# Two-layer mixer of S5, mLSTM, differential attention and memory cross-attention

A Trainium2 kernel in Tile, and a series of changes to it. Each change is traced through the code, then its result is given.

The large weights form one ordered `stream` of units: `do_load` brings a unit in by DMA, `do_split` makes an F32R high part on ScalarE and a low part on VectorE, and a loop such as `tok_group` or `chan_half` multiplies it on TensorE into PSUM tiles of tag `acc`. Most other work, such as norms, scans, attention, evacuation and transposes, sits in background generators, and each `used()` calls `bg_step`, which advances every live generator by its rate. Four gated branches are merged into `mg_t`, transposed into `th` and `tl`, and multiplied by `w_out`, followed by a norm and a residual. The framework orders accesses to each tile as the code issues them, so a generator must have issued its write before the unit that reads the tile is issued. Large operands share the slots of tag `b8`.

## The inputs

The reference program's inputs, by name, type and shape:

~~~text
x: float32 [1, 256, 2048]
mem: float32 [1, 256, 2048]
g_pre: float32 [2, 2048]
w_in: float32 [2, 2048, 21512]
s5_lam_re: float32 [2, 64, 64]
s5_lam_im: float32 [2, 64, 64]
s5_log_dt: float32 [2, 64]
s5_b_re: float32 [2, 64, 64, 16]
s5_b_im: float32 [2, 64, 64, 16]
s5_c_re: float32 [2, 64, 16, 64]
s5_c_im: float32 [2, 64, 16, 64]
s5_d: float32 [2, 1024]
s5_w_glu: float32 [2, 1024, 1024]
s5_b_glu: float32 [2, 1024]
ml_conv_w: float32 [2, 4, 2048]
ml_conv_b: float32 [2, 2048]
ml_b_i: float32 [2, 4]
ml_b_f: float32 [2, 4]
ml_norm_g: float32 [2, 1024]
da_lq1: float32 [2, 64]
da_lk1: float32 [2, 64]
da_lq2: float32 [2, 64]
da_lk2: float32 [2, 64]
da_subln_g: float32 [2, 128]
g_mem: float32 [2, 2048]
xa_w_kv: float32 [2, 2048, 2048]
w_branch: float32 [2, 4, 1024, 2048]
w_out: float32 [2, 2048, 2048]
g_post: float32 [2, 2048]
~~~

## The kernel

This version passes the check below. Parts that the changes do not touch are left out, as marked.

~~~python
import math
import numpy as np
import concourse.bass as bass
import concourse.tile as tile
from concourse import mybir
F32 = mybir.dt.float32
F32R = mybir.dt.float32r
I32 = mybir.dt.int32
AF = mybir.ActivationFunctionType
ALU = mybir.AluOpType
AX = mybir.AxisListType
PSUM = bass.MemoryType.PSUM
L = 2
D = 2048
EPS = 1e-6
MAGIC = 12582912.0
NEG = -1e30
LOG2E = 1.4426950408889634
LN2_HI = 0.693145751953125
LN2_LO = 1.42860682030941723212e-06
INV2PI = 1.0 / (2.0 * math.pi)
def _hi12(v):
    m, e = math.frexp(v)
    return math.ldexp(float(round(m * 4096)), e - 12)
# ... lines 25 to 28 left out
MLI, MLF, DAQ, DAK, DAV, DAZ, XAQ, XAZ, GATE = 7168, 7172, 7176, 8200, 9224, 10248, 11272, 12296, 13320
BRANCH_ORDER = (2, 1, 3, 0)
COLS = {}
# ... lines 32 to 37 left out
NCOL = _n
CONST = {}
# ... lines 40 to 44 left out
NCONST = _n
def constants():
    c = np.zeros((128, NCONST), np.float32)
    def put(name, a):
        s, e = CONST[name]
        c[:, s:e] = a.reshape(128, e - s)
# ... lines 51 to 66 left out
def tile_w(w):
    l, k, n = w.shape
    return np.ascontiguousarray(w.reshape(l, k // 256, 2, 128, n // 512, 512).transpose(0, 4, 1, 3, 2, 5))
def tile_c(w):
    l, k, n = w.shape
    return np.ascontiguousarray(w.reshape(l, k // 512, 4, 128, n // 256, 256).transpose(0, 4, 1, 3, 2, 5))
# ... lines 73 to 78 left out
GROUPS = in_groups()
GIDX = {c: i for i, c in enumerate(GROUPS)}
CHAN = (S5U, MLQ, MLK, XAQ, XAZ, S5Z)
# ... lines 82 to 97 left out
    def put(name, v):
        s, e = COLS[name]
        cols[:, :, s:e] = v
# ... lines 101 to 129 left out
INS = ("x", "mem", "mem_t", "w_in", "w_ch", "w_if", "w_k", "w_v", "w_br", "w_glu", "w_out", "cols", "s5_b", "s5_c", "lqk", "g_post", "consts")
LA = 3
def body(tc, x, mem, mem_t, w_in, w_ch, w_if, w_k, w_v, w_br, w_glu, w_out, cols, s5_b, s5_c, lqk, g_post, consts, out,
# ... lines 133 to 136 left out
    with ExitStack() as ctx:
        def pool(name, bufs, **kw):
            return ctx.enter_context(tc.tile_pool(name=name, bufs=bufs, **kw))
# ... lines 140 to 153 left out
        V, S, P = nc.vector, nc.scalar, nc.gpsimd
        cst = cp.tile([128, NCONST], F32, name="cst")
        def C(name, *shape):
            s, e = CONST[name]
            return cst[:, s:e]
# ... lines 159 to 161 left out
        kk = cp.tile([128, 4], F32, name="kk")
# ... lines 163 to 167 left out
        dummy = cp.tile([1, 2], F32, name="dummy")
        V.memset(dummy, 1.0)
        def act(out, in_, func, **kw):
            return S.activation(out=out, in_=in_, func=func, **kw)
        def tt(out, a, b, op):
            return V.tensor_tensor(out=out, in0=a, in1=b, op=op)
        def ts(out, a, s1, op0, s2=None, op1=None):
            if op1 is None:
                return V.tensor_scalar(out=out, in0=a, scalar1=s1, scalar2=None, op0=op0)
            return V.tensor_scalar(out=out, in0=a, scalar1=s1, scalar2=s2, op0=op0, op1=op1)
        def stt(out, a, s, b, op0, op1):
            return V.scalar_tensor_tensor(out=out, in0=a, scalar=s, in1=b, op0=op0, op1=op1)
        A_, M_, S_, X_ = ALU.add, ALU.mult, ALU.subtract, ALU.max
        def big(name):
            return b8.tile([128, 2048], F32, name=name, tag="b8")
        def bigr(name):
            t = b8.tile([128, 8, 256], F32R, name=name, tag="b8")
            return t
        def acc():
            return accp.tile([128, 512], F32, name="acc", tag="acc")
        def ps():
            return psp.tile([128, 512], F32, name="ps", tag="ps")
        def tap(name, ap):
            if name in taps:
                nc.sync.dma_start(out=taps[name], in_=ap)
        stream = []
        def add_units(ap, n):
            s = len(stream)
            for u in range(n):
                stream.append(ap[u])
            return s
        plan = []
        for l in range(depth):
# ... lines 201 to 203 left out
            for q in range(4):
                pl["k", q] = add_units(w_k[l, q], 4)
            def win(c0, l=l, pl=pl):
                pl["in", c0] = add_units(w_in[l, GIDX[c0]], 8)
            def wch(c0, l=l, pl=pl):
                for q in range(4):
                    pl["ch", c0, q] = add_units(w_ch[l, 4 * CHAN.index(c0) + q], 4)
# ... lines 211 to 220 left out
            wch(MLK)
            def phase(b, l=l, pl=pl):
                for n in range(4):
                    pl["in", GATE + b * D + n * 512] = add_units(w_in[l, GIDX[GATE + b * D + n * 512]], 8)
                    pl["br", b, n] = add_units(w_br[l, b, n], 4)
            phase(2)
            wch(XAQ)
            wch(XAZ)
            phase(1)
            wch(S5Z)
            phase(3)
            for g in range(2):
                pl["glu", g] = add_units(w_glu[l, g], 4)
            phase(0)
            for g in range(4):
                pl["out", g] = add_units(w_out[l, g], 8)
            plan.append(pl)
        NU = len(stream)
        raw, hl = {}, {}
        pos = {"load": 0, "split": 0, "use": 0}
        def shape3(i):
            ap = stream[i]
            return [128] + list(ap.shape[1:])
        def do_load(i):
            r = rawp.tile(shape3(i), F32, name="raw", tag="raw")
            nc.sync.dma_start(out=r, in_=stream[i])
            raw[i] = r
        def do_split(i):
            r = raw.pop(i)
            if i >= NU - 2:
                hlt = b8.tile([128, 2, 2, 512], F32R, name="whl", tag="b8")
                h, lo = hlt[:, 0], hlt[:, 1]
            else:
                h = whp.tile(shape3(i), F32R, name="wh", tag="wh")
                lo = wlp.tile(shape3(i), F32R, name="wl", tag="wl")
            for k in ((slice(0, 1), slice(1, None)) if i == 0 else (slice(None),)):
                S.copy(out=h[:, k], in_=r[:, k])
                tt(lo[:, k], r[:, k], h[:, k], S_)
            hl[i] = (h, lo)
        def ahead(i):
            while pos["load"] < min(NU, i + LA + 3) and pos["load"] < pos["split"] + 4:
                do_load(pos["load"])
                pos["load"] += 1
            while pos["split"] < min(NU, i + 1 + min(LA, max(0, (i - 1) // 2))):
                do_split(pos["split"])
                pos["split"] += 1
                if pos["load"] < min(NU, i + LA + 4):
                    do_load(pos["load"])
                    pos["load"] += 1
        bgs = []
        def bg_add(gen, rate=1.0, prio=1):
            b = {"g": gen, "rate": rate, "due": 0.0, "live": True, "prio": prio}
            bgs.append(b)
            bgs.sort(key=lambda e: e["prio"])
            return b
        def bg_one(b):
            if b["live"] and next(b["g"], "end") == "end":
                b["live"] = False
        def bg_step():
            for b in list(bgs):
                b["due"] += b["rate"]
                while b["live"] and b["due"] >= 1.0:
                    bg_one(b)
                    b["due"] -= 1.0
                if not b["live"] and b in bgs:
                    bgs.remove(b)
        def bg_finish(b):
            while b["live"]:
                bg_one(b)
            if b in bgs:
                bgs.remove(b)
        def use(i):
            assert i == pos["use"], (i, pos)
            ahead(i)
            r = hl.pop(i)
            return r
        def used():
            bg_step()
            pos["use"] += 1
        def mm3(o, ah, al, bh, bl, start, stop):
            nc.tensor.matmul(o, lhsT=ah, rhs=bh, start=start, stop=False, skip_group_check=True)
            nc.tensor.matmul(o, lhsT=ah, rhs=bl, start=False, stop=False, skip_group_check=True)
            nc.tensor.matmul(o, lhsT=al, rhs=bh, start=False, stop=stop, skip_group_check=True)
        def mmf(o, lhsT, rhs, start, stop):
            nc.tensor.matmul(o, lhsT=lhsT, rhs=rhs, start=start, stop=stop, skip_group_check=True)
        def tr(o, i):
            nc.tensor.transpose(o, i, ident)
        def tok_group(first, nu, ah, al):
            o = [acc(), acc()]
            for u in range(nu):
                wh, wl = use(first + u)
                for k in range(2):
                    kb = 2 * u + k
                    for t in range(2):
                        sl = slice(t * 128, t * 128 + 128)
                        mm3(o[t], ah(kb)[:, sl], al(kb)[:, sl], wh[:, k], wl[:, k],
                            u == 0 and k == 0, u == nu - 1 and k == 1)
                used()
            return o
        def tok_group_tail(first, nu, ah, al, fin):
            o = [acc(), acc()]
            ws = {}
            def part(u, t):
                sl = slice(t * 128, t * 128 + 128)
                for k in range(2):
                    kb = 2 * u + k
                    wh, wl = ws[u]
                    mm3(o[t], ah(kb)[:, sl], al(kb)[:, sl], wh[:, k], wl[:, k], kb == 0, kb == 2 * nu - 1)
            tail = LA + 2
            for u in range(nu - tail):
                ws[u] = use(first + u)
                for t in range(2):
                    part(u, t)
                used()
            for u in range(nu - tail, nu):
                ws[u] = use(first + u)
                part(u, 0)
                used()
            for t in range(2):
                for u in range(nu - tail, nu):
                    if t == 1:
                        part(u, t)
                fin(o, t)
        def chan_group(first, nu, ah, al):
            o = [acc(), acc()]
            for u in range(nu):
                wh, wl = use(first + u)
                for k in range(2):
                    kb = 2 * u + k
                    for m in range(4):
                        ms = slice(m * 128, m * 128 + 128)
                        mm3(o[m // 2][:, (m % 2) * 256:(m % 2) * 256 + 256], wh[:, k, ms], wl[:, k, ms],
                            ah(kb), al(kb), u == 0 and k == 0 and m % 2 == 0, u == nu - 1 and k == 1)
                used()
            return o
        def chan_half(first, nu, cat):
            o = [acc(), acc()]
            for u in range(nu):
                wh, wl = use(first + u)
                for k in range(4):
                    for m in range(2):
                        nc.tensor.matmul(o[m], lhsT=wh[:, k, m * 128:m * 128 + 128],
                                         rhs=cat(4 * u + k).rearrange("p a t -> p (a t)"),
                                         start=u == 0 and k == 0, stop=False, skip_group_check=True)
                for k in range(4):
                    for m in range(2):
                        nc.tensor.matmul(o[m][:, 0:256], lhsT=wl[:, k, m * 128:m * 128 + 128],
                                         rhs=cat(4 * u + k)[:, 0], start=False,
                                         stop=u == nu - 1 and k == 3, skip_group_check=True)
                used()
            return o
        def part_a(out, o):
            for m in range(2):
                act(out[:, m], o[m][:, 0:256], AF.Copy)
        def part_b(out, o):
            for m in range(2):
                tt(out[:, m], o[m][:, 256:512], out[:, m], A_)
        def pairs(name):
            return [b8.tile([128, 4, 2, 256], F32R, name=name, tag="b8") for _ in range(4)]
        def cat_of(ts_):
            return lambda kb: ts_[kb // 4][:, kb % 4]
        def part_of(ts_, i):
            return lambda kb: ts_[kb // 4][:, kb % 4, i]
        def rsqrt(out, ss, scale, n, eng=None):
            E = eng or V
            m = sm.tile([128, n], F32, name="rq", tag="sm")
            y = sm.tile([128, n], F32, name="ry", tag="sm")
            q = sm.tile([128, n], F32, name="rz", tag="sm")
            ts(m, ss, scale, M_, EPS, A_)
            V.tensor_scalar(out=q.bitcast(I32), in0=m.bitcast(I32), scalar1=1, scalar2=None,
                            op0=ALU.logical_shift_right)
            V.tensor_scalar(out=y.bitcast(I32), in0=q.bitcast(I32), scalar1=-1.0, scalar2=float(0x5F3759DF),
                            op0=M_, op1=A_)
            E.tensor_scalar(out=m, in0=m, scalar1=-0.5, scalar2=None, op0=M_)
            for i in range(3):
                if eng is None:
                    for c in range(n):
                        stt(q[:, c:c + 1], y[:, c:c + 1], m[:, c:c + 1], y[:, c:c + 1], M_, M_)
                    stt(out if i == 2 else y, q, 1.5, y, A_, M_)
                else:
                    E.tensor_tensor(out=q, in0=y, in1=y, op=M_)
                    E.tensor_tensor(out=q, in0=q, in1=m, op=M_)
                    E.tensor_scalar(out=q, in0=q, scalar1=1.5, scalar2=None, op0=A_)
                    E.tensor_tensor(out=out if i == 2 else y, in0=q, in1=y, op=M_)
        def mean_rs(src, rs, per=2):
            ss = sm.tile([128, 2], F32, name="ss", tag="sm")
            ssp = sm.tile([128, 2, 4], F32, name="ssq", tag="ssq", bufs=2)
            for t in range(2):
                for i in range(4):
                    jk = t2.tile([128, 512], F32, name="jk", tag="t2")
# ... lines 411 to 417 left out
        def norm_T(src, cl, gname, dst):
            rs = sm.tile([128, 2], F32, name="rs", tag="sm")
# ... lines 420 to 426 left out
        def scaled_T(src, cl, gname, dst):
# ... lines 428 to 437 left out
            def st_h(j):
                for i in range(2):
                    d = 2 * j + i
                    act(dst_h(d), held[j][:, i * 256:i * 256 + 256], AF.Identity, scale=cl[:, s + d:s + d + 1])
            def st_l(j):
                for i in range(2):
                    d = 2 * j + i
                    stt(dst_l(d), held[j][:, i * 256:i * 256 + 256], cl[:, s + d:s + d + 1],
                        dst_h(d), M_, S_)
            yield from ticks(8, 1, [(0, st_T), (1, st_h), (1, st_l)])
        def ticks(n, period, stages):
            starts = [i * period for i in range(n)] if isinstance(n, int) else n
            last = starts[-1] + max(o for o, _ in stages)
            for t in range(last + 1):
                for o, fn in sorted(stages, key=lambda e: -e[0]):
                    if t - o in starts:
                        fn(starts.index(t - o))
                yield
        def load_cols(l):
            c = sp.tile([128, NCOL], F32, name=f"cols{l}", tag=f"cols{l % 2}")
            nc.sync.dma_start(out=c, in_=cols[l])
            return c
        def mem_load(l):
            mt = [b8.tile([128, 8, 256], F32, name="memt", tag="b8") for _ in range(2)]
            def piece(j):
                d = 2 * j
                nc.sync.dma_start(out=mt[d // 8][:, d % 8:d % 8 + 2], in_=mem_t[:, d:d + 2])
            for j in range(5 if l == 0 else 8):
                piece(j)
                if l == 0 and j < 4:
                    do_load(pos["load"])
                    pos["load"] += 1
            return mt, piece
        def mem_T(l, cl, mt, piece):
            m = pairs("mhl")
            dst_h, dst_l = part_of(m, 0), part_of(m, 1)
            s, _ = COLS["g_mem"]
            def gen():
                for j in range(8):
                    if l == 0 and 0 < j < 4:
                        piece(j + 4)
                    for d in (2 * j, 2 * j + 1):
                        act(dst_h(d), mt[d // 8][:, d % 8], AF.Identity, scale=cl[:, s + d:s + d + 1])
                    for d in (2 * j, 2 * j + 1):
                        stt(dst_l(d), mt[d // 8][:, d % 8], cl[:, s + d:s + d + 1], dst_h(d), M_, S_)
                    yield
            return m, gen()
        def mem_stats():
            ssp = sm.tile([128, 2, 4], F32, name="ssq", tag="ssq", bufs=2)
            part = {}
            for _ in range(12):
                yield
            for n in range(10):
                if n < 8:
                    part[n] = t2.tile([128, 512], F32, name="mpart", tag="t2")
                    nc.sync.dma_start(out=part[n], in_=mem[(n % 2) * 128:(n % 2) * 128 + 128, (n // 2) * 512:(n // 2) * 512 + 512])
                if n > 1:
                    m = part.pop(n - 2)
                    act(m, m, AF.Square, accum_out=ssp[:, n % 2, (n - 2) // 2:(n - 2) // 2 + 1])
                yield
            ss = sm.tile([128, 2], F32, name="ss", tag="sm")
            V.tensor_reduce(out=ss, in_=ssp, axis=AX.X, op=A_)
            rsqrt(mrs, ss, 1.0 / D, 2, P)
            for _ in range(3):
                yield
            dg = t2.tile([128, 2, 128], F32, name="dg", tag="t2")
            for t in range(2):
                ts(dg[:, t], ident, mrs[:, t:t + 1], M_)
            yield
            yield
            yield
            p = ps()
            for t in range(2):
                mmf(p[:, t * 128:t * 128 + 128], ones2[:, 0:1].to_broadcast([128, 128]), dg[:, t], t == 0, True)
            yield
            act(mrb, p[:, 0:256], AF.Copy)
            yield
        def pcol(cl, name, i=0, rows=128):
            s = COLS[name][0] + i
            return cl[0:rows, s:s + 1]
# ... lines 518 to 546 left out
        def s5_prep(l, cl, st):
            ws = [t2.tile([128, 16, 32], F32, name=f"s5w{i}", tag="t2") for i in range(2)]
            keep = ("r", "phi", "ph", "plm", "fr", "fi")
            names = {}
            def T(n):
                if n in keep:
                    return sp.tile([128, 32], F32, name=f"s5{n}", tag=f"s{n}")
                i = names.setdefault(n, len(names))
                return ws[1][:, i] if i < 16 else ws[0][:, 7 + i - 16]
# ... lines 556 to 618 left out
        def s5_gen(l, cl, st):
            r, phi, ph, plm, fr, fi = (st[n] for n in ("r", "phi", "ph", "plm", "fr", "fi"))
            blk, e = {}, {}
            def bload(b):
                ct = t1.tile([128, 4, 2, 32], F32, name="ct", tag="ct", bufs=2)
                ub = t1.tile([128, 256], F32, name="ub", tag="ub", bufs=2)
# ... lines 625 to 627 left out
            def pload(c):
                rows = slice(32 * (c % 4), 32 * (c % 4) + 32)
                ur = t1.tile([96, 256], F32, name="ur", tag="ur", bufs=2)
                br = t1.tile([96, 2, 128], F32, name="br", tag="br", bufs=2)
# ... lines 632 to 634 left out
            def t_a(k):
                def f(i):
# ... lines 637 to 639 left out
                    rr = t1.tile([128, 256], F32, name="rr", tag="t1")
                    pp = t1.tile([128, 256], F32, name="pp", tag="t1")
# ... lines 642 to 645 left out
            def t_b(k):
                def f(i):
                    if k == 0:
                        e["nb"] = t2.tile([128, 2, 256], F32, name="nb", tag="tab", bufs=2)
# ... lines 650 to 657 left out
            def t_c(i):
                nb = e["nb"]
                ab = t2.tile([128, 2, 256], F32, name="ab", tag="tab", bufs=2)
# ... lines 661 to 664 left out
                if i % 2 == 0:
# ... lines 666 to 668 left out
                    q = t1.tile([128, 4, 2, 32], F32, name="cq", tag="t1")
# ... lines 670 to 676 left out
            def pair(k):
                def where(i):
                    c = 2 * i + k
                    return c, blk[c // 4], c % 4
                def tabs():
                    ab, nb = e["tab"]
                    return (ab[:, k].unsqueeze(1).to_broadcast([128, 2, 256]),
                            nb[:, k].unsqueeze(1).to_broadcast([128, 2, 256]))
                def f_h(i):
# ... lines 686 to 689 left out
                    us = t1.tile([96, 256], F32R, name="us", tag="us", bufs=1)
                    bs = t1.tile([96, 2, 128], F32R, name="bs", tag="bs", bufs=1)
# ... lines 692 to 694 left out
                def f_l(i):
                    ur, br = e.pop(("raw", 2 * i + k))
                    us, bs = e["us"], e["bs"]
                    tt(us[64:96], ur[64:96], us[64:96], S_)
                    tt(bs[32:64], br[32:64], bs[32:64], S_)
# ... lines 700 to 705 left out
                def f_rot(i):
                    cb, sb = tabs()
                    ta = t2.tile([128, 2, 256], F32, name="s5a", tag="s5", bufs=2)
                    tb = t2.tile([128, 2, 256], F32, name="s5b", tag="st", bufs=4)
# ... lines 710 to 720 left out
                def b_mul(i):
                    cb, sb = tabs()
                    e["tc"] = t2.tile([128, 2, 256], F32, name="s5c", tag="s5", bufs=2)
                    tt(e["ta"], e["tb"], cb, M_)
                    tt(e["tc"], e["tb"], sb, M_)
# ... lines 726 to 731 left out
                def c_mm(i):
# ... lines 733 to 735 left out
                    y = bk["y"] = psp.tile([128, 512], F32, name="yps", tag="yps", bufs=1)[:, 0:256]
# ... lines 737 to 755 left out
        def da_gen(l, cl, qT, kT, v, z, yh, yl):
            lam_init = 0.8 - 0.6 * math.exp(-0.3 * l)
            lqp = t2.tile([128, 8, 64], F32, name="lq", tag="t2")
# ... lines 759 to 762 left out
            e2 = sm.tile([128, 2], F32, name="e2", tag="sm")
            V.tensor_reduce(out=e2, in_=pr, axis=AX.X, op=A_)
            act(e2, e2, AF.Exp)
            nlam = sp.tile([128, 1], F32, name="nlam", tag="nlam")
            stt(nlam, e2[:, 1:2], -lam_init, e2[:, 0:1], A_, S_)
            gcol = sp.tile([128, 1], F32, name="dag", tag="dag")
# ... lines 769 to 782 left out
            def s_max(h):
                e = held[h]
                s = t3.tile([128, 2, 384], F32, name="das", tag="t3")
                mx = sm.tile([128, 4], F32, name="damx", tag="sm")
# ... lines 787 to 792 left out
            def s_exp(h):
                e = held[h]
                s, mx = e["s"], e["mx"]
                den = sm.tile([128, 4], F32, name="daden", tag="sm")
# ... lines 797 to 803 left out
            def s_mix(h):
                e = held[h]
                s, den = e["s"], e["den"]
                rd = sm.tile([128, 4], F32, name="dard", tag="sm")
                V.reciprocal(out=rd, in_=den)
                cf = sm.tile([128, 2], F32, name="dacf", tag="sm")
# ... lines 810 to 822 left out
            def a_cp(h):
                e = held[h]
                pT = t2.tile([128, 384], F32, name="dapT", tag="t2")
                act(pT, e["pt"], AF.Copy)
                e["pT"] = pT
# ... lines 828 to 836 left out
            def o_sq(h):
                e = held[h]
                y = t2.tile([128, 2, 128], F32, name="day", tag="t2")
                ss = sm.tile([128, 2], F32, name="dass", tag="sm")
# ... lines 841 to 845 left out
            def o_rs(h):
                e = held[h]
                ss = e["ss"]
                rsqrt(ss, ss, 1.0 / 128, 2, P)
                P.tensor_tensor(out=ss, in0=ss, in1=e["r2"][:, :, 0], op=M_)
            def o_y(h):
                e = held[h]
                y, ss, vs = e["y"], e["ss"], slice(h * 128, h * 128 + 128)
                for q in range(2):
                    stt(y[:, q], y[:, q], ss[:, q:q + 1], z[:, q, vs], M_, M_)
# ... lines 856 to 861 left out
            def y_h(h):
                act(yh[:, h], held[h]["py"], AF.Identity, scale=gcol)
            def y_l(h):
                stt(yl[:, h], held.pop(h)["py"], gcol, yh[:, h], M_, S_)
            yield from ticks(8, 7, [(0, s_mm), (1, s_max), (2, s_exp), (4, s_mix), (7, a_T), (8, a_cp), (10, o_mm),
                                    (11, o_sq), (12, o_rs), (15, o_y), (17, y_T), (18, y_h), (18, y_l)])
        def if_split(l, wif):
            r = t2.tile([128, 16, 8], F32, name="wifr", tag="t2")
# ... lines 870 to 879 left out
        def ml_rows(cl, wif, hb, lb, st):
# ... lines 881 to 890 left out
            w = [t2.tile([4, 2, 256], F32, name=f"mlw{i}", tag="t2") for i in range(2)]
# ... lines 892 to 894 left out
            R = t2.tile([128, 256], F32, name="mlR", tag="t2")
# ... lines 896 to 925 left out
            G = sp.tile([128, 2, 4], F32, name="mlG", tag="mlG")
            eam = sp.tile([128, 2, 4], F32, name="mleam", tag="mleam")
# ... lines 928 to 931 left out
        def ml_gen(l, cl, st, q8, k8, v, gate, yh, yl):
            G, eam = st["G"], st["eam"]
            hg = sp.tile([128, 8], F32, name="mlhg", tag="mlhg")
# ... lines 935 to 938 left out
            def r_load(h):
                pm = t2.tile([128, 256], F32, name="mlpm", tag="t2")
                nc.gpsimd.dma_start(out=pm, in_=rdr[h].partition_broadcast(128))
                held[h] = {"pm": pm}
# ... lines 943 to 949 left out
            def s_arg(h):
                e = held[h]
                pm = e["pm"]
                E = t2.tile([128, 384], F32, name="mlE", tag="t2")
# ... lines 954 to 957 left out
            def s_exp(h):
                act(held[h]["E"], held[h]["E"], AF.Exp)
            def s_mul(h):
                e = held[h]
                stt(e["E"], e["p"], 1.0 / 16, e["E"], M_, M_)
            def o_mm(h):
                E = held[h]["E"]
# ... lines 965 to 969 left out
            def o_den(h):
                e = held[h]
                rec = sm.tile([128, 2], F32, name="mlrec", tag="sm")
                dn = sm.tile([128, 2], F32, name="mldn", tag="sm")
# ... lines 974 to 979 left out
            def o_sq(h):
                e = held[h]
                y = t2.tile([128, 2, 256], F32, name="mly", tag="t2")
                ss = sm.tile([128, 2], F32, name="mlss", tag="sm")
# ... lines 984 to 986 left out
            def o_rs(h):
                e = held[h]
                rsqrt(e["ss"], e["ss"], 1.0 / 256, 2, P)
                P.tensor_tensor(out=e["ss"], in0=e["ss"], in1=e["rec"], op=M_)
            def o_y(h):
                e = held[h]
                for q in range(2):
                    stt(e["y"][:, q], e["pn"][q][:, 0:256], e["ss"][:, q:q + 1], gate[:, q, h * 256:h * 256 + 256], M_, M_)
# ... lines 995 to 1000 left out
            def y_h(h):
                for d in range(2):
                    act(yh[:, 2 * h + d], held[h]["py"][:, d], AF.Identity, scale=hg[:, 2 * h + d:2 * h + d + 1])
            def y_l(h):
                for d in range(2):
                    stt(yl[:, 2 * h + d], held[h]["py"][:, d], hg[:, 2 * h + d:2 * h + d + 1], yh[:, 2 * h + d], M_, S_)
# ... lines 1007 to 1012 left out
        def xa_gen(l, qT, kT, v, z, yh, yl):
# ... lines 1014 to 1020 left out
            def s_max(h):
                mx = sm.tile([128, 2], F32, name="xamx", tag="sm")
                V.tensor_reduce(out=mx, in_=held[h]["p"], axis=AX.X, op=X_)
                ts(mx, mx, -0.0625, M_)
                held[h]["mx"] = mx
            def s_exp(h):
                e = held[h]
                den = sm.tile([128, 2], F32, name="xaden", tag="sm")
                s = t2.tile([128, 2, 256], F32, name="xas", tag="t2")
# ... lines 1030 to 1032 left out
            def s_nrm(h):
                e = held[h]
                V.reciprocal(out=e["den"], in_=e["den"])
                for q in range(2):
                    ts(e["s"][:, q], e["s"][:, q], e["den"][:, q:q + 1], M_)
# ... lines 1038 to 1043 left out
            def a_cp(h):
                pT = t2.tile([128, 2, 256], F32, name="xapT", tag="t2")
                act(pT, held[h]["pt"], AF.Copy)
                held[h]["pT"] = pT
# ... lines 1048 to 1054 left out
            def y_f(h):
                y = t2.tile([128, 2, 256], F32, name="xay", tag="t2")
                tt(y, held[h]["po"], z[:, 2 * h:2 * h + 2], M_)
                held[h]["y"] = y
            def y_h(h):
                act(yh[:, 2 * h:2 * h + 2], held[h]["y"], AF.Copy)
            def y_l(h):
                tt(yl[:, 2 * h:2 * h + 2], held[h]["y"], yh[:, 2 * h:2 * h + 2], S_)
            yield from ticks(4, 8, [(0, s_mm), (1, s_max), (2, s_exp), (3, s_nrm), (8, a_T), (9, a_cp), (16, o_mm),
                                    (17, y_f), (18, y_h), (19, y_l)])
        xmid = dr.tile([256, D], F32, name="xmid")
        udr = dr.tile([8, 128, 256], F32, name="udr")
        ydr = dr.tile([8, 128, 256], F32, name="ydr")
        kdr = dr.tile([128, 2048], F32, name="kdr")
        vdr = dr.tile([128, 2048], F32, name="vdr")
        rdr = dr.tile([4, 256], F32, name="rdr")
        def seq(*fns):
            def g():
                for f in fns:
                    yield f()
            return g()
        def seq_gen(*gens):
            for g in gens:
                yield from g
        def evac(*fns):
            return bg_add(seq(*fns))
        def blk2(t):
            return t.rearrange("p (b t) -> p b t", b=2)
        cl = sp.tile([128, NCOL], F32, name="cols0", tag="cols0")
        mrs = sp.tile([128, 2], F32, name="mrs", tag="mrs")
        mrb = sp.tile([128, 256], F32, name="mrb", tag="mrb")
        ie = CONST["ident"][1]
        act(dummy, dummy, AF.Identity)
        nc.sync.dma_start(out=cl, in_=cols[0])
        mc, mgen = mem_T(0, cl, *mem_load(0))
        x_t = [big("x"), big("x")]
        def x_load():
            nc.sync.dma_start(out=cst[:, 0:ie], in_=consts[:, 0:ie])
            for _ in range(4):
                yield
            for i in range(4):
                for t in range(2):
                    sl = slice(i * 512, i * 512 + 512)
                    nc.sync.dma_start(out=x_t[t][:, sl], in_=x[t * 128:(t + 1) * 128, sl])
                    yield
            nc.sync.dma_start(out=cst[:, ie:], in_=consts[:, ie:])
        warm = t2.tile([128, 256], F32, name="warm", tag="t2")
        V.memset(warm, 0.0)
        def warmup(n):
            pw = ps()
            for _ in range(n):
                mmf(pw[:, 0:256], warm[:, 0:128], warm, True, True)
        warmup(6)
        next(mgen)
        bg_add(mgen)
        mst = bg_add(mem_stats())
        cl_n = mt_n = None
        for l in range(depth):
            pl = plan[l]
            last = l == depth - 1
            hc = pairs("hhl")
            mcat, mhb, mlb = cat_of(mc), part_of(mc, 0), part_of(mc, 1)
# ... lines 1117 to 1151 left out
            def u_evac(o, q):
                ut = t2.tile([128, 2, 256], F32, name="ut", tag="t2")
# ... lines 1154 to 1164 left out
            wif = b8.tile([128, 16, 128], F32R, name="wif", tag="b8")
# ... lines 1166 to 1168 left out
            def rope_gen(o, dst, g):
                r = []
                for t in range(2):
# ... lines 1172 to 1174 left out
                    a = t2.tile([128, 512], F32, name="ra", tag="t2")
                    b = t2.tile([128, 512], F32, name="rb", tag="t2")
# ... lines 1177 to 1212 left out
            mv = b8.tile([128, 2, 4, 272], F32, name="mlv", tag="b8")
            P.memset(mv[:, :, :, 256:258], 1.0)
            mg = big("mlg").rearrange("p (t d) -> p t d", t=2)
            def z_gen(o, g):
                zt = []
                for t in range(2):
                    zz = t2.tile([128, 512], F32, name="mlz", tag="t2")
# ... lines 1220 to 1226 left out
            for c0, dst, fn in ((MLV, mv, AF.Copy), (MLO, mg, AF.Tanh), (MLZ, None, None)):
                for g in range(2):
# ... lines 1229 to 1231 left out
                    else:
                        def ev(o=o, g=g, dst=dst, fn=fn):
                            for t in range(2):
                                if dst is mv:
# ... lines 1236 to 1241 left out
            def conv_gen(o, dst, off, q):
                def wc(j, blk):
                    return pcol(cl, "conv_w", 16 * j + blk)
                sm_ = t2.tile([128, 2, 256], F32, name="cs", tag="t2")
# ... lines 1246 to 1249 left out
                tmp = t2.tile([128, 2, 256], F32, name="cv", tag="t2")
# ... lines 1251 to 1274 left out
            def phase(b, y, last_cb=None, mid_cb=None):
                yhb, ylb = (lambda kb: y[0][:, kb]), (lambda kb: y[1][:, kb])
                def sig(o, gs):
                    for t in range(2):
                        gt = t2.tile([128, 512], F32, name="gt", tag="t2")
                        act(gt, o[t], AF.Tanh, scale=0.5)
                        gs.append(gt)
                def merge(o, gs, n, fst):
                    sl = slice(n * 512, n * 512 + 512)
                    for t in range(2):
                        if fst:
                            stt(mg_t[t][:, sl], gs[t], 1.0, o[t], A_, M_)
                        else:
                            stt(gs[t], gs[t], 1.0, o[t], A_, M_)
                            tt(mg_t[t][:, sl], mg_t[t][:, sl], gs[t], A_)
                for n in range(4):
                    gs = []
                    o = tok_group(pl["in", GATE + b * D + n * 512], 8, hb, lb)
                    evac(lambda o=o, gs=gs: sig(o, gs))
                    if mid_cb and n == 3:
                        mid_cb()
                    o = tok_group(pl["br", b, n], 4, yhb, ylb)
                    evac(lambda o=o, gs=gs, n=n, fst=first[0]: merge(o, gs, n, fst))
                    if last_cb:
                        last_cb(n)
                first[0] = False
# ... lines 1301 to 1303 left out
            def two(dst, q):
                return dst[:, 2 * q:2 * q + 2]
            def silu(dst, q):
                act(dst[:, 2 * q:2 * q + 2], dst[:, 2 * q:2 * q + 2], AF.Silu)
# ... lines 1308 to 1331 left out
            hb_glu = sp.tile([128, 8], F32, name="hb_glu", tag="hb_glu")
# ... lines 1333 to 1342 left out
                def g_h(b):
                    act(gh[:, 2 * b:2 * b + 2], ys[:, 2 * b:2 * b + 2], AF.Copy)
                def g_l(b):
                    tt(gl[:, 2 * b:2 * b + 2], ys[:, 2 * b:2 * b + 2], gh[:, 2 * b:2 * b + 2], S_)
                def g_m(b):
                    stt(ys[:, 2 * b:2 * b + 2], ys[:, 2 * b:2 * b + 2], 0.5, sz[:, 2 * b:2 * b + 2], M_, M_)
                yield from ticks(4, 1, [(0, g_h), (1, g_l), (2, g_m)])
            def s5_cb(n):
                if n == 1:
                    bg_finish(s5b)
                    s5t["bg"] = bg_add(glu_in())
# ... lines 1354 to 1357 left out
            def glu_out(o, g):
                sgs = {}
                def s_a(m):
                    if m % 2 == 0:
                        sgs[m // 2] = t2.tile([128, 2, 256], F32, name="sg", tag="t2")
                    act(sgs[m // 2][:, m % 2], o[m // 2][:, (m % 2) * 256:(m % 2) * 256 + 256], AF.Tanh,
                        scale=0.5, bias=hb_glu[:, 4 * g + m:4 * g + m + 1])
                def two(fn):
                    return lambda i: fn(i, slice(4 * g + 2 * i, 4 * g + 2 * i + 2))
                yield from ticks(2, 1, [
                    (0, lambda i: (s_a(2 * i), s_a(2 * i + 1))),
                    (1, two(lambda i, sl: stt(sgs[i], sgs[i], 1.0, ys[:, sl], A_, M_))),
                    (2, two(lambda i, sl: act(ys5[0][:, sl], sgs[i], AF.Copy))),
                    (3, two(lambda i, sl: tt(ys5[1][:, sl], sgs[i], ys5[0][:, sl], S_)))])
            for g in range(2):
                o = chan_group(pl["glu", g], 4, lambda kb: gh[:, kb], lambda kb: gl[:, kb])
                bg_add(glu_out(o, g))
            th = [None, None]
            tl = [None, None]
            def merged_V(n):
                if n % 2 == 0:
                    th[n // 2] = bigr("th")
                    tl[n // 2] = bigr("tl")
                d = (4 * n) % 8
                yield
                yield
                for t in range(2):
                    mt = t2.tile([128, 4, 128], F32, name="mgT", tag="t2")
                    src = mg_t[t][:, n * 512:n * 512 + 512].rearrange("p (k j c) -> p k j c", k=4, j=4)
                    for q in range(4):
                        for j in range(4):
                            V.transpose(mt[32 * j:32 * j + 32, :, 32 * q:32 * q + 32], src[32 * q:32 * q + 32, :, j])
                        yield
                    o = slice(t * 128, t * 128 + 128)
                    act(th[n // 2][:, d:d + 4, o], mt, AF.Copy, scale=0.5)
                    yield
                    stt(tl[n // 2][:, d:d + 4, o], mt, 0.5, th[n // 2][:, d:d + 4, o], M_, S_)
            def merged_T(n):
                if n % 2 == 0:
                    th[n // 2] = bigr("th")
                    tl[n // 2] = bigr("tl")
                yield
                yield
                held = {}
                def m_T(i):
                    p = ps()
                    for k in range(2):
                        d = 4 * n + 2 * i + k
                        for t in range(2):
                            tr(p[:, k * 256 + t * 128:k * 256 + t * 128 + 128], mg_t[t][:, d * 128:d * 128 + 128])
                    held[i] = blk2(p)
                def m_h(i):
                    d = (4 * n + 2 * i) % 8
                    act(th[n // 2][:, d:d + 2], held[i], AF.Copy, scale=0.5)
                def m_l(i):
                    d = (4 * n + 2 * i) % 8
                    stt(tl[n // 2][:, d:d + 2], held[i], 0.5, th[n // 2][:, d:d + 2], M_, S_)
                yield from ticks(2, 1, [(0, m_T), (1, m_h), (1, m_l)])
            def next_mem():
                nonlocal cl_n, mt_n
                cl_n = load_cols(l + 1)
                mt_n = mem_load(l + 1)
            phase(0, ys5, lambda n: bg_add((merged_V if n < 3 else merged_T)(n)), None if last else next_mem)
            if not last:
                mc, mgen = mem_T(l + 1, cl_n, *mt_n)
                mgb = bg_add(mgen)
            gp = big("gp")
            nc.gpsimd.dma_start(out=gp, in_=g_post[l].partition_broadcast(128))
            o_t = [big("o"), big("o")]
            ssp = sp.tile([128, 2, 4], F32, name="ssp", tag="ssp")
            xr = []
            xsrc = x if l == 0 else xmid
            def o_evac(o, n, t):
                sl = slice(n * 512, n * 512 + 512)
                jk = t2.tile([128, 512], F32, name="jk", tag="t2")
                act(jk, o[t], AF.Square, accum_out=ssp[:, t, n:n + 1])
                tt(o_t[t][:, sl], o[t], gp[:, sl], M_)
            def o_gen(o):
                for t in range(2):
                    o_evac(o, 3, t)
                yield
                ss = sm.tile([128, 2], F32, name="pss", tag="sm")
                V.tensor_reduce(out=ss, in_=ssp, axis=AX.X, op=A_)
                rsqrt(ss, ss, 1.0 / D, 2, P)
                for _ in range(3):
                    yield
                for i in range(4):
                    sl = slice(i * 512, i * 512 + 512)
                    for t in range(2):
                        stt(o_t[t][:, sl], o_t[t][:, sl], ss[:, t:t + 1], xr[t][:, sl], M_, A_)
                    yield
                for t in range(2):
                    nc.gpsimd.dma_start(out=xmid[t * 128:(t + 1) * 128], in_=o_t[t])
            def o_fin(t):
                ss = sm.tile([128, 1], F32, name="pss", tag="sm")
                V.tensor_reduce(out=ss, in_=ssp[:, t], axis=AX.X, op=A_)
                rs = sm.tile([128, 1], F32, name="prs", tag="sm")
                rsqrt(rs, ss, 1.0 / D, 1)
                for i in range(4):
                    sl = slice(i * 512, i * 512 + 512)
                    stt(o_t[t][:, sl], o_t[t][:, sl], rs, xr[t][:, sl], M_, A_)
                    nc.sync.dma_start(out=out[t * 128:(t + 1) * 128, sl], in_=o_t[t][:, sl])
            def thb(kb):
                return th[kb // 8][:, kb % 8]
            def tlb(kb):
                return tl[kb // 8][:, kb % 8]
            for n in range(4):
                if n == 3:
                    if not last:
                        bg_finish(mgb)
                    for t in range(2):
                        xr.append(big("xr"))
                        nc.sync.dma_start(out=xr[t], in_=xsrc[t * 128:(t + 1) * 128])
                    if last:
                        pass
                if n < 3 or not last:
                    o = tok_group(pl["out", n], 8, thb, tlb)
                    if n < 3:
                        evac(lambda o=o, n=n: [o_evac(o, n, t) for t in range(2)])
                    else:
                        tail = o_gen(o)
                else:
                    o = tok_group_tail(pl["out", n], 8, thb, tlb, lambda o, t: (o_evac(o, 3, t), o_fin(t)))
            x_t = o_t
            if not last:
                cl = cl_n
_OUT = ((1, 256, 2048), "float32")
def kernel(**inputs):
    import concourse.bacc as _bacc
    from concourse.bass_utils import run_bass_kernel_spmd as _run
    arr = layout(inputs)
    nc = _bacc.Bacc("TRN2", target_bir_lowering=False, num_devices=1, dynamic_dma_scratch_size=4096)
    arrays, args = {}, {}
    for name in INS:
        a = np.ascontiguousarray(arr[name])
        arrays[f"in_{name}"] = a
        args[name] = nc.dram_tensor(f"in_{name}", a.shape, mybir.dt.from_np(a.dtype), kind="ExternalInput").ap()
    o = nc.dram_tensor("out_0_dram", _OUT[0], F32, kind="ExternalOutput").ap()
# ... lines 1496 to 1502 left out
~~~

## The check

Each version is built for the chip and then run in the instruction-level simulator with its race detector on. The run must end, and the outputs must be finite and agree with the reference within bounds. A version can fail by a data race (a PSUM bank conflict among them), a semaphore race, a deadlock, NaN or inf, wrong values, a read of memory that it has not written, or a refusal by the build. The simulator fills memory that was never written with NaN and refuses most reads of bytes that still belong to an earlier tile. Tile gives a tile its slot at its first write; tiles of one tag take their slots in the order in which the code first writes them, while other ready work may be reordered; a deadlock over slots is found when the kernel is built.

## Change 1, to the kernel above

This one passes the check and is taken as given; a later change starts from it.

~~~diff
--- before.py
+++ after.py
@@ -232,8 +232,8 @@
             for g in range(2):
                 pl["glu", g] = add_units(w_glu[l, g], 4)
             phase(0)
-            for g in range(4):
-                pl["out", g] = add_units(w_out[l, g], 8)
+            for g, a, b in ((0, 0, 6), (1, 0, 6), (0, 6, 8), (1, 6, 8), (2, 0, 8), (3, 0, 8)):
+                pl["out", g, a] = add_units(w_out[l, g, a:b], b - a)
             plan.append(pl)
         NU = len(stream)
         raw, hl = {}, {}
@@ -317,6 +317,20 @@
                             u == 0 and k == 0, u == nu - 1 and k == 1)
                 used()
             return o
+        def tok_two(firsts, nu, cut, ah, al, done):
+            o = [[acc(), acc()] for _ in range(2)]
+            for g, a, b in ((0, 0, cut), (1, 0, cut), (0, cut, nu), (1, cut, nu)):
+                for u in range(a, b):
+                    wh, wl = use(firsts[g, a] + u - a)
+                    for k in range(2):
+                        kb = 2 * u + k
+                        for t in range(2):
+                            sl = slice(t * 128, t * 128 + 128)
+                            mm3(o[g][t], ah(kb)[:, sl], al(kb)[:, sl], wh[:, k], wl[:, k],
+                                kb == 0, kb == 2 * nu - 1)
+                    if u == nu - 1:
+                        done(o[g], g)
+                    used()
         def tok_group_tail(first, nu, ah, al, fin):
             o = [acc(), acc()]
             ws = {}
@@ -1387,37 +1401,17 @@
                     for q in range(4):
                         for j in range(4):
                             V.transpose(mt[32 * j:32 * j + 32, :, 32 * q:32 * q + 32], src[32 * q:32 * q + 32, :, j])
-                        yield
+                        if q < 3:
+                            yield
                     o = slice(t * 128, t * 128 + 128)
                     act(th[n // 2][:, d:d + 4, o], mt, AF.Copy, scale=0.5)
                     yield
                     stt(tl[n // 2][:, d:d + 4, o], mt, 0.5, th[n // 2][:, d:d + 4, o], M_, S_)
-            def merged_T(n):
-                if n % 2 == 0:
-                    th[n // 2] = bigr("th")
-                    tl[n // 2] = bigr("tl")
-                yield
-                yield
-                held = {}
-                def m_T(i):
-                    p = ps()
-                    for k in range(2):
-                        d = 4 * n + 2 * i + k
-                        for t in range(2):
-                            tr(p[:, k * 256 + t * 128:k * 256 + t * 128 + 128], mg_t[t][:, d * 128:d * 128 + 128])
-                    held[i] = blk2(p)
-                def m_h(i):
-                    d = (4 * n + 2 * i) % 8
-                    act(th[n // 2][:, d:d + 2], held[i], AF.Copy, scale=0.5)
-                def m_l(i):
-                    d = (4 * n + 2 * i) % 8
-                    stt(tl[n // 2][:, d:d + 2], held[i], 0.5, th[n // 2][:, d:d + 2], M_, S_)
-                yield from ticks(2, 1, [(0, m_T), (1, m_h), (1, m_l)])
             def next_mem():
                 nonlocal cl_n, mt_n
                 cl_n = load_cols(l + 1)
                 mt_n = mem_load(l + 1)
-            phase(0, ys5, lambda n: bg_add((merged_V if n < 3 else merged_T)(n)), None if last else next_mem)
+            phase(0, ys5, lambda n: bg_add(merged_V(n)), None if last else next_mem)
             if not last:
                 mc, mgen = mem_T(l + 1, cl_n, *mt_n)
                 mgb = bg_add(mgen)
@@ -1461,7 +1455,9 @@
                 return th[kb // 8][:, kb % 8]
             def tlb(kb):
                 return tl[kb // 8][:, kb % 8]
-            for n in range(4):
+            tok_two({(g, a): pl["out", g, a] for g in range(2) for a in (0, 6)}, 8, 6, thb, tlb,
+                    lambda o, n: evac(lambda: [o_evac(o, n, t) for t in range(2)]))
+            for n in range(2, 4):
                 if n == 3:
                     if not last:
                         bg_finish(mgb)
@@ -1471,13 +1467,13 @@
                     if last:
                         pass
                 if n < 3 or not last:
-                    o = tok_group(pl["out", n], 8, thb, tlb)
+                    o = tok_group(pl["out", n, 0], 8, thb, tlb)
                     if n < 3:
                         evac(lambda o=o, n=n: [o_evac(o, n, t) for t in range(2)])
                     else:
                         tail = o_gen(o)
                 else:
-                    o = tok_group_tail(pl["out", n], 8, thb, tlb, lambda o, t: (o_evac(o, 3, t), o_fin(t)))
+                    o = tok_group_tail(pl["out", n, 0], 8, thb, tlb, lambda o, t: (o_evac(o, 3, t), o_fin(t)))
             x_t = o_t
             if not last:
                 cl = cl_n
~~~

## Change 2, on top of change 1

~~~diff
--- before.py
+++ after.py
@@ -1401,8 +1401,7 @@
                     for q in range(4):
                         for j in range(4):
                             V.transpose(mt[32 * j:32 * j + 32, :, 32 * q:32 * q + 32], src[32 * q:32 * q + 32, :, j])
-                        if q < 3:
-                            yield
+                        yield
                     o = slice(t * 128, t * 128 + 128)
                     act(th[n // 2][:, d:d + 4, o], mt, AF.Copy, scale=0.5)
                     yield
~~~

The change makes `merged_V` yield after every `q`, including the last, so each call takes two more background steps. Two things are to be checked: whether the last `tl` write of `merged_V(3)` is issued before `tok_two` reads unit 6 of group 0, and whether `merged_V(2)` finishes before units 4 and 5 of group 0 are read.

`last_cb(3)` adds `merged_V(3)` after the last branch unit of `phase(0)`, and each later `used()` advances it one step, its `rate` being 1.0. Steps 1 and 2 are the leading yields. Steps 3 to 6 transpose t = 0, 7 writes `th`, and 8 writes `tl` and starts t = 1. Steps 9 to 11 finish those transposes, 12 writes `th`, 13 writes `tl`. `tok_two` runs units 0 to 5 of group 0 and 0 to 5 of group 1 before unit 6 of group 0, which is twelve `used()` calls. Step 13 is still outstanding.

`merged_V(2)` is added before the 8 gate and 4 branch units of n = 3, so 12 of its 13 steps are done when `phase(0)` ends. The last comes in the `used()` of unit 0, ahead of units 4 and 5.

Unit 6 starts at `kb` = 12, which `tlb` maps to `tl[1][:, 4]`. Columns 0:128 come from step 8. For t = 1 the third matmul of `mm3` reads columns 128:256, which step 13 has not written. Those bytes of the `b8` slot still belong to an earlier tile, so the read is refused.

Verdict: it reads memory that it has not written, or goes out of bounds.

Result: the version read memory that it had not written, or went out of bounds.

~~~text
RuntimeError: Attempt to read data for sbuf tensor tl_11759 (id: 1970) accessed memory that's potentially conflicting with
  - gl_10254 (line 184, 
~~~

## Change 3, to the kernel above

~~~diff
--- before.py
+++ after.py
@@ -357,16 +357,21 @@
             o = [acc(), acc()]
             for u in range(nu):
                 wh, wl = use(first + u)
-                for k in range(4):
-                    for m in range(2):
-                        nc.tensor.matmul(o[m], lhsT=wh[:, k, m * 128:m * 128 + 128],
-                                         rhs=cat(4 * u + k).rearrange("p a t -> p (a t)"),
-                                         start=u == 0 and k == 0, stop=False, skip_group_check=True)
-                for k in range(4):
-                    for m in range(2):
-                        nc.tensor.matmul(o[m][:, 0:256], lhsT=wl[:, k, m * 128:m * 128 + 128],
-                                         rhs=cat(4 * u + k)[:, 0], start=False,
-                                         stop=u == nu - 1 and k == 3, skip_group_check=True)
+                def long(last, u=u, wh=wh):
+                    for k in range(4):
+                        for m in range(2):
+                            nc.tensor.matmul(o[m], lhsT=wh[:, k, m * 128:m * 128 + 128],
+                                             rhs=cat(4 * u + k).rearrange("p a t -> p (a t)"),
+                                             start=u == 0 and k == 0, stop=last and k == 3, skip_group_check=True)
+                def short(last, u=u, wl=wl):
+                    for k in range(4):
+                        for m in range(2):
+                            nc.tensor.matmul(o[m][:, 0:256], lhsT=wl[:, k, m * 128:m * 128 + 128],
+                                             rhs=cat(4 * u + k)[:, 0], start=False, stop=last and k == 3,
+                                             skip_group_check=True)
+                ops = (long, short) if u % 2 == 0 else (short, long)
+                ops[0](False)
+                ops[1](u == nu - 1)
                 used()
             return o
         def part_a(out, o):
@@ -476,11 +481,12 @@
                 for j in range(8):
                     if l == 0 and 0 < j < 4:
                         piece(j + 4)
-                    for d in (2 * j, 2 * j + 1):
-                        act(dst_h(d), mt[d // 8][:, d % 8], AF.Identity, scale=cl[:, s + d:s + d + 1])
-                    for d in (2 * j, 2 * j + 1):
-                        stt(dst_l(d), mt[d // 8][:, d % 8], cl[:, s + d:s + d + 1], dst_h(d), M_, S_)
-                    yield
+                    for ds in (((0,), (1,)) if l == 0 and j == 0 else ((2 * j, 2 * j + 1),)):
+                        for d in ds:
+                            act(dst_h(d), mt[d // 8][:, d % 8], AF.Identity, scale=cl[:, s + d:s + d + 1])
+                        for d in ds:
+                            stt(dst_l(d), mt[d // 8][:, d % 8], cl[:, s + d:s + d + 1], dst_h(d), M_, S_)
+                        yield
             return m, gen()
         def mem_stats():
             ssp = sm.tile([128, 2, 4], F32, name="ssq", tag="ssq", bufs=2)
~~~

The change alternates the order of the `wh` and `wl` matmuls by unit in `chan_half`, and splits the first step of layer 0's `mem_T` into two, one block each. Two things are to be checked: whether the first matmul into each `o[m]` carries `start` and covers every column used later, and whether each block of `mhl` is written before the unit that reads it.

In `chan_half` unit 0 is even, so `long` goes first. Its matmuls with k = 0 carry `start` for m = 0 and m = 1, and their `rhs` flattens two parts of 256 columns, so all 512 columns of `o[m]` are covered. `short` only adds to columns 0:256 afterwards. With 4 units the last is odd and `long` closes it with `stop`. This place holds.

`mem_T` now yields after block 0 alone when `l == 0 and j == 0`. The setup still calls `next(mgen)` once before `bg_add(mgen)`, and further steps come from `bg_step` inside `used()`, after a unit's matmuls. When unit 0 is issued, one step has run and only block 0 of `mhl` exists.

The stream opens with memory projections: the `w_k` units are added before `win` and `wch` are even defined. A unit covers more than one block: `kb = 2 * u + k` gives 0 and 1 for unit 0, and `cat(4 * u + k)` gives 0 to 3. So unit 0 reads block 1 of the first `mhl` tile, while the step that writes it is issued only in the following `used()`. The read meets bytes that were never written.

Verdict: it reads memory that it has not written, or goes out of bounds.

Result: the version read memory that it had not written, or went out of bounds.

~~~text
RuntimeError: Attempt to read data for sbuf tensor mhl_129 (id: 18) accessed memory that's uninitialized
~~~

## Change 4, to the kernel above

~~~diff
--- before.py
+++ after.py
@@ -357,16 +357,21 @@
             o = [acc(), acc()]
             for u in range(nu):
                 wh, wl = use(first + u)
-                for k in range(4):
-                    for m in range(2):
-                        nc.tensor.matmul(o[m], lhsT=wh[:, k, m * 128:m * 128 + 128],
-                                         rhs=cat(4 * u + k).rearrange("p a t -> p (a t)"),
-                                         start=u == 0 and k == 0, stop=False, skip_group_check=True)
-                for k in range(4):
-                    for m in range(2):
-                        nc.tensor.matmul(o[m][:, 0:256], lhsT=wl[:, k, m * 128:m * 128 + 128],
-                                         rhs=cat(4 * u + k)[:, 0], start=False,
-                                         stop=u == nu - 1 and k == 3, skip_group_check=True)
+                def long(last, u=u, wh=wh):
+                    for k in range(4):
+                        for m in range(2):
+                            nc.tensor.matmul(o[m], lhsT=wh[:, k, m * 128:m * 128 + 128],
+                                             rhs=cat(4 * u + k).rearrange("p a t -> p (a t)"),
+                                             start=u == 0 and k == 0, stop=last and k == 3, skip_group_check=True)
+                def short(last, u=u, wl=wl):
+                    for k in range(4):
+                        for m in range(2):
+                            nc.tensor.matmul(o[m][:, 0:256], lhsT=wl[:, k, m * 128:m * 128 + 128],
+                                             rhs=cat(4 * u + k)[:, 0], start=False, stop=last and k == 3,
+                                             skip_group_check=True)
+                ops = (long, short) if u % 2 == 0 else (short, long)
+                ops[0](False)
+                ops[1](u == nu - 1)
                 used()
             return o
         def part_a(out, o):
~~~

The change puts the two matmul passes of `chan_half` into `long` and `short` and swaps their order on odd units. Two things are to be checked: whether the first matmul into each `o[m]` is still the full-width one with `start` set, and whether `stop` falls on the last matmul into each `o[m]` for the `nu` in use.

For u = 0 the test `u % 2 == 0` selects `(long, short)`. The first matmul into each `o[m]` is therefore `long` with k = 0, where `start=u == 0 and k == 0` is true. Its `rhs` is `cat(0)` flattened from 2 by 256 to 512 columns, the full width of the `[128, 512]` accumulator, which is one PSUM bank. The Trainium skill's PSUM page says that such a matmul clears the bank's written bits and overwrites, and that later ones without the flag add where the bit is set. `short` follows on columns 0:256, already set, and on unit 1 `short` may go first because unit 0 has set every column.

`w_k` and `w_ch` add 4 units per group, and the assertion in `use` ties a loop to that count. The last unit is u = 3, which is odd, so `ops[1]` is `long` and receives True. `stop` falls on k = 3 for m = 0 and m = 1, the last matmul into each `o[m]`, across all 512 columns.

`do_split` issues both `h` and `lo` before `use` returns, so `short` going first reads a written `wl`. The same products are summed in another order.

Verdict: it passes the check.

Result: the version passed the check.

## Change 5, on top of change 4

This one passes the check and is taken as given; some later changes start from it.

~~~diff
--- before.py
+++ after.py
@@ -253,9 +253,11 @@
             else:
                 h = whp.tile(shape3(i), F32R, name="wh", tag="wh")
                 lo = wlp.tile(shape3(i), F32R, name="wl", tag="wl")
-            for k in ((slice(0, 1), slice(1, None)) if i == 0 else (slice(None),)):
+            for k in ((slice(0, 1), slice(1, None)) if i < 2 else (slice(None),)):
                 S.copy(out=h[:, k], in_=r[:, k])
                 tt(lo[:, k], r[:, k], h[:, k], S_)
+                if i == 0 and k.start == 0:
+                    next(mgen)
             hl[i] = (h, lo)
         def ahead(i):
             while pos["load"] < min(NU, i + LA + 3) and pos["load"] < pos["split"] + 4:
@@ -311,6 +313,13 @@
                 wh, wl = use(first + u)
                 for k in range(2):
                     kb = 2 * u + k
+                    if first + u < 2:
+                        for a, b in ((ah, wh), (al, wh), (ah, wl)):
+                            for t in range(2):
+                                nc.tensor.matmul(o[t], lhsT=a(kb)[:, t * 128:t * 128 + 128], rhs=b[:, k],
+                                                 start=kb == 0 and a is ah and b is wh, stop=False,
+                                                 skip_group_check=True)
+                        continue
                     for t in range(2):
                         sl = slice(t * 128, t * 128 + 128)
                         mm3(o[t], ah(kb)[:, sl], al(kb)[:, sl], wh[:, k], wl[:, k],
@@ -481,11 +490,12 @@
                 for j in range(8):
                     if l == 0 and 0 < j < 4:
                         piece(j + 4)
-                    for d in (2 * j, 2 * j + 1):
-                        act(dst_h(d), mt[d // 8][:, d % 8], AF.Identity, scale=cl[:, s + d:s + d + 1])
-                    for d in (2 * j, 2 * j + 1):
-                        stt(dst_l(d), mt[d // 8][:, d % 8], cl[:, s + d:s + d + 1], dst_h(d), M_, S_)
-                    yield
+                    for ds in (((0,), (1,)) if l == 0 and j == 0 else ((2 * j, 2 * j + 1),)):
+                        for d in ds:
+                            act(dst_h(d), mt[d // 8][:, d % 8], AF.Identity, scale=cl[:, s + d:s + d + 1])
+                        for d in ds:
+                            stt(dst_l(d), mt[d // 8][:, d % 8], cl[:, s + d:s + d + 1], dst_h(d), M_, S_)
+                        yield
             return m, gen()
         def mem_stats():
             ssp = sm.tile([128, 2, 4], F32, name="ssq", tag="ssq", bufs=2)
@@ -1089,11 +1099,14 @@
         mrs = sp.tile([128, 2], F32, name="mrs", tag="mrs")
         mrb = sp.tile([128, 256], F32, name="mrb", tag="mrb")
         ie = CONST["ident"][1]
+        gs_, ge_ = COLS["g_mem"]
+        nc.scalar.dma_start(out=cl[:, gs_:ge_], in_=cols[0][:, gs_:ge_])
+        mc, mgen = mem_T(0, cl, *mem_load(0))
         act(dummy, dummy, AF.Identity)
-        nc.sync.dma_start(out=cl, in_=cols[0])
-        mc, mgen = mem_T(0, cl, *mem_load(0))
         x_t = [big("x"), big("x")]
         def x_load():
+            for a, b in ((0, gs_), (ge_, NCOL)):
+                nc.sync.dma_start(out=cl[:, a:b], in_=cols[0][:, a:b])
             nc.sync.dma_start(out=cst[:, 0:ie], in_=consts[:, 0:ie])
             for _ in range(4):
                 yield
~~~

## Change 6, on top of change 5

~~~diff
--- before.py
+++ after.py
@@ -1466,15 +1466,23 @@
                     yield
                 for t in range(2):
                     nc.gpsimd.dma_start(out=xmid[t * 128:(t + 1) * 128], in_=o_t[t])
+            pre = sm.tile([128, 2, 2], F32, name="pre", tag="pre", bufs=1)
+            def o_pre():
+                V.tensor_reduce(out=pre[:, 0], in_=ssp[:, :, 0:3], axis=AX.X, op=A_)
+                ts(pre[:, 0], pre[:, 0], 1.0 / D, M_, EPS, A_)
+                ts(pre[:, 1], pre[:, 0], -0.5, M_)
+                act(dummy, dummy, AF.Sqrt)
             def o_fin(t):
-                ss = sm.tile([128, 1], F32, name="pss", tag="sm")
-                V.tensor_reduce(out=ss, in_=ssp[:, t], axis=AX.X, op=A_)
-                rs = sm.tile([128, 1], F32, name="prs", tag="sm")
-                rsqrt(rs, ss, 1.0 / D, 1)
-                for i in range(4):
-                    sl = slice(i * 512, i * 512 + 512)
-                    stt(o_t[t][:, sl], o_t[t][:, sl], rs, xr[t][:, sl], M_, A_)
-                    nc.sync.dma_start(out=out[t * 128:(t + 1) * 128, sl], in_=o_t[t][:, sl])
+                r, m, q, rs = (sm.tile([128, 1], F32, name=f"pn{i}", tag="sm") for i in range(4))
+                act(r, ssp[:, t, 3:4], AF.Sqrt, scale=1.0 / D, bias=pre[:, 0, t:t + 1])
+                ts(m, ssp[:, t, 3:4], -0.5 / D, M_, pre[:, 1, t:t + 1], A_)
+                V.reciprocal(out=r, in_=r)
+                stt(q, r, m, r, M_, M_)
+                stt(rs, q, 1.5, r, A_, M_)
+                for a, b in ((0, 512), (512, 1024), (1024, 1536), (1536, 1792), (1792, 2048)):
+                    stt(o_t[t][:, a:b], o_t[t][:, a:b], rs, xr[t][:, a:b], M_, A_)
+                    q_ = nc.scalar if t == 1 and b == 2048 else nc.sync
+                    q_.dma_start(out=out[t * 128:(t + 1) * 128, a:b], in_=o_t[t][:, a:b])
             def thb(kb):
                 return th[kb // 8][:, kb % 8]
             def tlb(kb):
@@ -1491,7 +1499,8 @@
                 if n < 3 or not last:
                     o = tok_group(pl["out", n], 8, thb, tlb)
                     if n < 3:
-                        evac(lambda o=o, n=n: [o_evac(o, n, t) for t in range(2)])
+                        ev = lambda o=o, n=n: [o_evac(o, n, t) for t in range(2)]
+                        evac(*((ev, o_pre) if last and n == 2 else (ev,)))
                     else:
                         tail = o_gen(o)
                 else:
~~~

The change replaces `rsqrt` in `o_fin` with a `Sqrt` activation, a reciprocal and one Newton step, using partial sums that `o_pre` puts in `pre`, and stores the last columns in smaller pieces. Two things are to be checked: whether `o_pre` runs after group 2's `ssp` writes and before `o_fin` reads `pre`, and whether the new formula yields the reciprocal square root of mean plus `EPS`.

In the last layer, `evac(*((ev, o_pre) ...))` is added after `tok_group` of group 2, and `seq` runs one function per step. `tok_group_tail` has 8 units, each with a `used()`. The first runs `ev`, which writes `ssp[:, t, 2:3]` for both `t`; the second runs `o_pre`, which reads columns 0:3. Columns 0 and 1 were written in the first `used()` of groups 1 and 2. `fin` is called only after all 8 `used()` calls, so `pre` is written before `o_fin` reads it, and `o_evac(o, 3, t)` writes column 3 just ahead. In the other layer `pre` is neither written nor read, so it takes no slot there.

Let v be the sum of squares over `D` plus `EPS`. `pre[:, 0]` holds the first three groups' share with `EPS`, and the activation adds column 3 over `D`, so `r` is sqrt(v) and `m` is -0.5 v. After `V.reciprocal`, `q` is r·m·r and `rs` is (1.5 - 0.5 v r²) r, a Newton step for the reciprocal square root, which reduces a small relative error to about 1.5 times its square.

The five store pieces cover 0 to 2048 without overlap, each after the `stt` that writes it.

Verdict: it passes the check.

Result: the version passed the check.

## Change 7, on top of change 5

~~~diff
--- before.py
+++ after.py
@@ -253,11 +253,9 @@
             else:
                 h = whp.tile(shape3(i), F32R, name="wh", tag="wh")
                 lo = wlp.tile(shape3(i), F32R, name="wl", tag="wl")
-            for k in ((slice(0, 1), slice(1, None)) if i < 2 else (slice(None),)):
+            for k in ((slice(0, 1), slice(1, None)) if i == 0 else (slice(None),)):
                 S.copy(out=h[:, k], in_=r[:, k])
                 tt(lo[:, k], r[:, k], h[:, k], S_)
-                if i == 0 and k.start == 0:
-                    next(mgen)
             hl[i] = (h, lo)
         def ahead(i):
             while pos["load"] < min(NU, i + LA + 3) and pos["load"] < pos["split"] + 4:
@@ -1466,15 +1464,23 @@
                     yield
                 for t in range(2):
                     nc.gpsimd.dma_start(out=xmid[t * 128:(t + 1) * 128], in_=o_t[t])
+            pre = sm.tile([128, 2, 2], F32, name="pre", tag="pre", bufs=1)
+            def o_pre():
+                V.tensor_reduce(out=pre[:, 0], in_=ssp[:, :, 0:3], axis=AX.X, op=A_)
+                ts(pre[:, 0], pre[:, 0], 1.0 / D, M_, EPS, A_)
+                ts(pre[:, 1], pre[:, 0], -0.5, M_)
+                act(dummy, dummy, AF.Sqrt)
             def o_fin(t):
-                ss = sm.tile([128, 1], F32, name="pss", tag="sm")
-                V.tensor_reduce(out=ss, in_=ssp[:, t], axis=AX.X, op=A_)
-                rs = sm.tile([128, 1], F32, name="prs", tag="sm")
-                rsqrt(rs, ss, 1.0 / D, 1)
-                for i in range(4):
-                    sl = slice(i * 512, i * 512 + 512)
-                    stt(o_t[t][:, sl], o_t[t][:, sl], rs, xr[t][:, sl], M_, A_)
-                    nc.sync.dma_start(out=out[t * 128:(t + 1) * 128, sl], in_=o_t[t][:, sl])
+                r, m, q, rs = (sm.tile([128, 1], F32, name=f"pn{i}", tag="sm") for i in range(4))
+                act(r, ssp[:, t, 3:4], AF.Sqrt, scale=1.0 / D, bias=pre[:, 0, t:t + 1])
+                ts(m, ssp[:, t, 3:4], -0.5 / D, M_, pre[:, 1, t:t + 1], A_)
+                V.reciprocal(out=r, in_=r)
+                stt(q, r, m, r, M_, M_)
+                stt(rs, q, 1.5, r, A_, M_)
+                for a, b in ((0, 512), (512, 1024), (1024, 1536), (1536, 1792), (1792, 2048)):
+                    stt(o_t[t][:, a:b], o_t[t][:, a:b], rs, xr[t][:, a:b], M_, A_)
+                    q_ = nc.scalar if t == 1 and b == 2048 else nc.sync
+                    q_.dma_start(out=out[t * 128:(t + 1) * 128, a:b], in_=o_t[t][:, a:b])
             def thb(kb):
                 return th[kb // 8][:, kb % 8]
             def tlb(kb):
@@ -1491,7 +1497,8 @@
                 if n < 3 or not last:
                     o = tok_group(pl["out", n], 8, thb, tlb)
                     if n < 3:
-                        evac(lambda o=o, n=n: [o_evac(o, n, t) for t in range(2)])
+                        ev = lambda o=o, n=n: [o_evac(o, n, t) for t in range(2)]
+                        evac(*((ev, o_pre) if last and n == 2 else (ev,)))
                     else:
                         tail = o_gen(o)
                 else:
~~~

The change takes the `mgen` advance out of `do_split`, splits only unit 0 in two parts, and gives `o_fin` a `Sqrt`-based norm fed by `o_pre`. Two things are to be checked: whether `o_pre` fills `pre` from complete `ssp` columns before `o_fin` reads it, and whether the remaining `mgen` steps write each `mhl` block before the unit that reads it.

`evac` receives `(ev, o_pre)` for `last and n == 2`. The `used()` of unit 0 in `tok_group_tail` runs `ev`, completing `ssp` columns 0 to 2, and that of unit 1 runs `o_pre`. `fin` comes after all 8 `used()` calls, so `o_fin` finds `pre` complete and column 3 written by `o_evac`. This place holds.

In the version it starts from, `mem_T` splits layer 0's first step: block 0, a yield, block 1, a yield. `next(mgen)` before `bg_add(mgen)` supplies block 0, and the `next(mgen)` inside `do_split(0)` supplied block 1 before `use(0)` returned. The change deletes that call but leaves the split step. Remaining advances come from `bg_step` in `used()`, after a unit's matmuls, so only block 0 exists when unit 0 is issued.

`tok_group` handles stream units 0 and 1 in the branch `if first + u < 2`. For unit 0 and k = 0, `kb` is 0 and all three passes find their data. For k = 1, `kb` is 1, and the first matmul, with `a is ah`, reads block 1 of the first `mhl` tile. Its write is issued one `used()` later, so the read meets memory that was never written.

Verdict: it reads memory that it has not written, or goes out of bounds.

Result: the version read memory that it had not written, or went out of bounds.

~~~text
RuntimeError: Attempt to read data for sbuf tensor mhl_128 (id: 18) accessed memory that's uninitialized
~~~

## Change 8, to the kernel above

~~~diff
--- before.py
+++ after.py
@@ -1417,7 +1417,7 @@
                 nonlocal cl_n, mt_n
                 cl_n = load_cols(l + 1)
                 mt_n = mem_load(l + 1)
-            phase(0, ys5, lambda n: bg_add((merged_V if n < 3 else merged_T)(n)), None if last else next_mem)
+            phase(0, ys5, lambda n: bg_add(merged_V(n)), None if last else next_mem)
             if not last:
                 mc, mgen = mem_T(l + 1, cl_n, *mt_n)
                 mgb = bg_add(mgen)
~~~

The change prepares the last quarter of the merged activations with `merged_V`, as the other three quarters are, in place of `merged_T`. Two things are to be checked: whether the Vector block transposes for `n == 3` place each element in `th` and `tl` where `merged_T` did, and whether all their writes are issued before output group 0 reads units 6 and 7.

`src[32 * q:32 * q + 32, :, j]` holds tokens 32q to 32q + 31 and, for each k, columns 128k + 32j to 128k + 32j + 31. The block transpose goes to partitions 32j and columns 32q of `mt`, so `mt[p, k, tok]` is column 128k + p of token `tok`. With n = 3, `d` is 4, and blocks 4 to 7 of `th[1]` and `tl[1]` receive the layout and factor 0.5 that `m_h` and `m_l` give. This place holds.

`merged_V(3)` is added after the last branch unit and advances once per `used()`. Steps 1 and 2 are leading yields, and 3 to 6 are the transposes of t = 0. Step 7 writes `th` for t = 0, 8 writes `tl`, 12 writes `th` for t = 1, 13 writes `tl`.

Output group 0 takes its 8 units in a row, so only six `used()` calls precede unit 6. Its first matmul has `kb` = 12 and reads `th[1][:, 4]`, columns 0:128, due in step 7. `merged_V(2)` has written only blocks 0 to 3 of that tile. The bytes read still belong to an earlier tile of tag `b8`, and the read is refused.

Verdict: it reads memory that it has not written, or goes out of bounds.

Result: the version read memory that it had not written, or went out of bounds.

~~~text
RuntimeError: Attempt to read data for sbuf tensor th_11758 (id: 1969) accessed memory that's potentially conflicting with
  - yxal_7997 (line 184, 
~~~
